# Turning merged column block 1 through DMA like blocks 0 and 2, with the Winograd input sums of the first output half split into their own generator

A Trainium2 kernel in Tile, reviewed for correctness before it was run.

## The reference

~~~python
import jax, jax.numpy as jnp
from jax import lax
import numpy as np
D_MODEL = 2048
BATCH = 1
SEQ = 256
DEPTH = 1
GDN_HEADS = 8
GDN_HEAD_DIM = 128
GDN_WIDTH = GDN_HEADS * GDN_HEAD_DIM
CONV_WIDTH = 4
GDN_CHUNK = 64
MOBA_HEADS = 8
MOBA_HEAD_DIM = 128
MOBA_WIDTH = MOBA_HEADS * MOBA_HEAD_DIM
MOBA_BLOCK = 256
MOBA_TOPK = 3
MOBA_QCHUNK = 128
NORM_EPS = 1e-6
NEG_INF = -1e30
SPLITS = (3 * GDN_WIDTH, GDN_WIDTH, GDN_HEADS, GDN_HEADS, 3 * MOBA_WIDTH, MOBA_WIDTH, D_MODEL, D_MODEL)
IN_WIDTH = 3 * GDN_WIDTH + GDN_WIDTH + 2 * GDN_HEADS + 3 * MOBA_WIDTH + MOBA_WIDTH + 2 * D_MODEL
kernel_name = "hybrid_gdn_moba_gated_merge"
def rms_norm(x, w):
    xf = x.astype(jnp.float32)
    y = xf * lax.rsqrt(jnp.mean(xf * xf, axis=-1, keepdims=True) + NORM_EPS)
    return (y * w.astype(jnp.float32)).astype(x.dtype)
def l2_normalize(x):
    return x * lax.rsqrt(jnp.sum(x * x, axis=-1, keepdims=True) + NORM_EPS)
def causal_depthwise_conv(x, w):
    K = w.shape[0]
    S = x.shape[1]
    xp = jnp.pad(x, ((0, 0), (K - 1, 0), (0, 0)))
    out = w[0] * xp[:, 0:S]
    for j in range(1, K):
        out = out + w[j] * xp[:, j:j + S]
    return out
def gated_delta_rule(q, k, v, beta, g):
    B, H, S, dk = q.shape
    dv = v.shape[-1]
    C = GDN_CHUNK
    N = S // C
    q = q * (dk ** -0.5)
    q = q.reshape(B, H, N, C, dk)
    k = k.reshape(B, H, N, C, dk)
    v = v.reshape(B, H, N, C, dv)
    beta = beta.reshape(B, H, N, C)
    g = jnp.cumsum(g.reshape(B, H, N, C), axis=-1)
    kb = k * beta[..., None]
    vb = v * beta[..., None]
    incl = jnp.tril(jnp.ones((C, C), dtype=bool))
    strict = jnp.tril(jnp.ones((C, C), dtype=bool), -1)
    decay = jnp.exp(jnp.where(incl, g[..., :, None] - g[..., None, :], NEG_INF))
    L = jnp.where(strict, jnp.einsum('bhnid,bhnjd->bhnij', kb, k) * decay, 0.0)
    eye = jnp.eye(C, dtype=jnp.float32)
    T = lax.linalg.triangular_solve(L + eye, jnp.broadcast_to(eye, L.shape), left_side=True, lower=True)
    u = jnp.einsum('bhnij,bhnje->bhnie', T, vb)
    w = jnp.einsum('bhnij,bhnjd->bhnid', T, kb * jnp.exp(g)[..., None])
    intra = jnp.where(incl, jnp.einsum('bhnid,bhnjd->bhnij', q, k) * decay, 0.0)
    qg = q * jnp.exp(g)[..., None]
    kdec = k * jnp.exp(g[..., -1:] - g)[..., None]
    g_last = jnp.exp(g[..., -1])
    xs = (jnp.moveaxis(qg, 2, 0), jnp.moveaxis(kdec, 2, 0), jnp.moveaxis(u, 2, 0),
          jnp.moveaxis(w, 2, 0), jnp.moveaxis(intra, 2, 0), jnp.moveaxis(g_last, 2, 0))
    def step(state, inp):
        qg_i, kd_i, u_i, w_i, a_i, gl_i = inp
        v_new = u_i - jnp.einsum('bhcd,bhde->bhce', w_i, state)
        o = jnp.einsum('bhcd,bhde->bhce', qg_i, state) + jnp.einsum('bhij,bhje->bhie', a_i, v_new)
        state = state * gl_i[..., None, None] + jnp.einsum('bhcd,bhce->bhde', kd_i, v_new)
        return state, o
    state0 = jnp.zeros((B, H, dk, dv), jnp.float32)
    _, o = lax.scan(step, state0, xs)
    return jnp.moveaxis(o, 0, 2).reshape(B, H, S, dv)
def moba_attention(q, k, v):
    B, S, H, d = q.shape
    NB = -(-S // MOBA_BLOCK)
    S_pad = NB * MOBA_BLOCK
    QC = MOBA_QCHUNK
    NQ = S // QC
    k_sel = min(MOBA_TOPK, NB)
    pad = ((0, 0), (0, S_pad - S), (0, 0), (0, 0))
    kp = jnp.pad(k, pad).reshape(B, NB, MOBA_BLOCK, H, d).transpose(0, 3, 1, 2, 4)
    vp = jnp.pad(v, pad).reshape(B, NB, MOBA_BLOCK, H, d).transpose(0, 3, 1, 2, 4)
    kmean = jnp.mean(kp.astype(jnp.float32), axis=3)
    qh = q.transpose(0, 2, 1, 3)
    gate = jnp.einsum('bhsd,bhnd->bhsn', qh.astype(jnp.float32), kmean)
    q_blk = jnp.arange(S) // MOBA_BLOCK
    fully_past = jnp.arange(NB)[None, :] < q_blk[:, None]
    gate = jnp.where(fully_past, gate, NEG_INF)
    _, idx = lax.top_k(gate, k_sel)
    q_steps = qh.reshape(B, H, NQ, QC, d).transpose(0, 2, 1, 3, 4).reshape(B * NQ, H, QC, d)
    idx_steps = idx.reshape(B, H, NQ, QC, k_sel).transpose(0, 2, 1, 3, 4).reshape(B * NQ, H, QC, k_sel)
    b_ids = jnp.repeat(jnp.arange(B, dtype=jnp.int32), NQ)
    c_ids = jnp.tile(jnp.arange(NQ, dtype=jnp.int32), B)
    scale = MOBA_HEAD_DIM ** -0.5
    hh = jnp.arange(H)[:, None, None]
    def step(args):
        qc, ic, b, c = args
        kb = kp[b]
        vb = vp[b]
        kg = kb[hh, ic]
        vg = vb[hh, ic]
        own = (c * QC) // MOBA_BLOCK
        ko = lax.dynamic_index_in_dim(kb, own, axis=1, keepdims=False)
        vo = lax.dynamic_index_in_dim(vb, own, axis=1, keepdims=False)
        s_past = jnp.einsum('hqd,hqjpd->hqjp', qc, kg, preferred_element_type=jnp.float32)
        s_past = s_past.reshape(H, QC, k_sel * MOBA_BLOCK)
        s_own = jnp.einsum('hqd,hpd->hqp', qc, ko, preferred_element_type=jnp.float32)
        t_abs = c * QC + jnp.arange(QC)
        slot_ok = jnp.arange(k_sel)[None, :] < (t_abs // MOBA_BLOCK)[:, None]
        slot_ok = jnp.broadcast_to(slot_ok[:, :, None], (QC, k_sel, MOBA_BLOCK)).reshape(QC, k_sel * MOBA_BLOCK)
        own_ok = (own * MOBA_BLOCK + jnp.arange(MOBA_BLOCK))[None, :] <= t_abs[:, None]
        mask = jnp.concatenate([slot_ok, own_ok], axis=-1)[None]
        s = jnp.concatenate([s_past, s_own], axis=-1) * scale
        p = jax.nn.softmax(jnp.where(mask, s, NEG_INF), axis=-1).astype(vg.dtype)
        p_past = p[..., :k_sel * MOBA_BLOCK].reshape(H, QC, k_sel, MOBA_BLOCK)
        p_own = p[..., k_sel * MOBA_BLOCK:]
        return (jnp.einsum('hqjp,hqjpd->hqd', p_past, vg)
                + jnp.einsum('hqp,hpd->hqd', p_own, vo))
    o = lax.map(step, (q_steps, idx_steps, b_ids, c_ids))
    return o.reshape(B, NQ, H, QC, d).transpose(0, 1, 3, 2, 4).reshape(B, S, H * d)
def hybrid_mixer(h, w_in, conv_w, a_log, dt_bias, gdn_norm_w, w_branch_a, w_branch_b, w_out):
    B, S, _ = h.shape
    proj = h @ w_in
    offsets = []
    acc = 0
    for n in SPLITS[:-1]:
        acc += n
        offsets.append(acc)
    gdn_qkv, gdn_z, gdn_b, gdn_a, moba_qkv, moba_z, gate_a, gate_b = jnp.split(proj, offsets, axis=-1)
    qkv = jax.nn.silu(causal_depthwise_conv(gdn_qkv, conv_w)).astype(jnp.float32)
    qa, ka, va = jnp.split(qkv, 3, axis=-1)
    to_heads = lambda t: t.reshape(B, S, GDN_HEADS, GDN_HEAD_DIM).transpose(0, 2, 1, 3)
    qa, ka, va = l2_normalize(to_heads(qa)), l2_normalize(to_heads(ka)), to_heads(va)
    beta = jax.nn.sigmoid(gdn_b.astype(jnp.float32)).transpose(0, 2, 1)
    g = (-jnp.exp(a_log.astype(jnp.float32))
         * jax.nn.softplus(gdn_a.astype(jnp.float32) + dt_bias.astype(jnp.float32))).transpose(0, 2, 1)
    oa = gated_delta_rule(qa, ka, va, beta, g).transpose(0, 2, 1, 3)
    oa = oa * lax.rsqrt(jnp.mean(oa * oa, axis=-1, keepdims=True) + NORM_EPS)
    za = gdn_z.astype(jnp.float32).reshape(B, S, GDN_HEADS, GDN_HEAD_DIM)
    oa = (oa * gdn_norm_w.astype(jnp.float32) * jax.nn.silu(za)).reshape(B, S, GDN_WIDTH).astype(h.dtype)
    u_a = oa @ w_branch_a
    qb, kb, vb = jnp.split(moba_qkv, 3, axis=-1)
    to_mh = lambda t: t.reshape(B, S, MOBA_HEADS, MOBA_HEAD_DIM)
    ob = moba_attention(to_mh(qb), to_mh(kb), to_mh(vb)).astype(h.dtype)
    ob = ob * jax.nn.silu(moba_z)
    u_b = ob @ w_branch_b
    merged = jax.nn.sigmoid(gate_a) * u_a + jax.nn.sigmoid(gate_b) * u_b
    return merged @ w_out
def setup_inputs(seed: int = 0) -> dict:
    key = jax.random.key(seed)
    ks = jax.random.split(key, 12)
    f32 = jnp.float32
    x = jax.random.normal(ks[0], (BATCH, SEQ, D_MODEL), f32)
    pre_norm_w = 1.0 + 0.05 * jax.random.normal(ks[1], (DEPTH, D_MODEL), f32)
    w_in = jax.random.normal(ks[2], (DEPTH, D_MODEL, IN_WIDTH), f32) * (D_MODEL ** -0.5)
    conv_w = jax.random.normal(ks[3], (DEPTH, CONV_WIDTH, 3 * GDN_WIDTH), f32) * (CONV_WIDTH ** -0.5)
    a_log = jnp.log(jax.random.uniform(ks[4], (DEPTH, GDN_HEADS), f32, minval=1.0, maxval=16.0))
    dt = jnp.exp(jax.random.uniform(ks[5], (DEPTH, GDN_HEADS), f32, minval=np.log(1e-3), maxval=np.log(1e-1)))
    dt_bias = dt + jnp.log(-jnp.expm1(-dt))
    gdn_norm_w = 1.0 + 0.05 * jax.random.normal(ks[6], (DEPTH, GDN_HEAD_DIM), f32)
    w_branch_a = jax.random.normal(ks[7], (DEPTH, GDN_WIDTH, D_MODEL), f32) * (GDN_WIDTH ** -0.5)
    w_branch_b = jax.random.normal(ks[8], (DEPTH, MOBA_WIDTH, D_MODEL), f32) * (MOBA_WIDTH ** -0.5)
    w_out = jax.random.normal(ks[9], (DEPTH, D_MODEL, D_MODEL), f32) * (D_MODEL ** -0.5)
    post_norm_w = 1.0 + 0.05 * jax.random.normal(ks[10], (DEPTH, D_MODEL), f32)
    return {"x": x, "pre_norm_w": pre_norm_w, "w_in": w_in, "conv_w": conv_w, "a_log": a_log,
            "dt_bias": dt_bias, "gdn_norm_w": gdn_norm_w, "w_branch_a": w_branch_a,
            "w_branch_b": w_branch_b, "w_out": w_out, "post_norm_w": post_norm_w}
def reference(x, pre_norm_w, w_in, conv_w, a_log, dt_bias, gdn_norm_w, w_branch_a, w_branch_b, w_out, post_norm_w):
    for l in range(DEPTH):
        h = rms_norm(x, pre_norm_w[l])
        y = hybrid_mixer(h, w_in[l], conv_w[l], a_log[l], dt_bias[l], gdn_norm_w[l],
                         w_branch_a[l], w_branch_b[l], w_out[l])
        x = x + rms_norm(y, post_norm_w[l])
    return x
_drawn_inputs = setup_inputs
def setup_inputs(seed=0):
    import zlib
    import numpy as np
    out = dict(_drawn_inputs(seed))
    spreads = {}
    factors = {}
    for name, (base, spread) in spreads.items():
        noise = np.random.default_rng([zlib.crc32(name.encode()), seed]).standard_normal(out[name].shape)
        drawn = base * np.exp(spread * noise) if base else spread * noise
        out[name] = __import__('jax').numpy.asarray(drawn.astype(out[name].dtype))
    for name, factor in factors.items():
        out[name] = (out[name] * factor).astype(out[name].dtype)
    return out
~~~

## The kernel before

This version passed the check below.

Parts that the change does not touch are left out, as marked.

~~~python
from contextlib import ExitStack
import concourse.bass as bass
import concourse.tile as tile
from concourse import mybir
from concourse.masks import make_identity
from concourse._compat import with_exitstack
F32 = mybir.dt.float32
F32R = mybir.dt.float32r
BF16 = mybir.dt.bfloat16
AF = mybir.ActivationFunctionType
ALU = mybir.AluOpType
AX = mybir.AxisListType
P = 128
EPS = 1e-6
NEG = -1e30
WARM = 2
WARM2 = 1
STATS = 1, 2, 4, 5
PG_WAIT = 3.5
PGT_WAIT = 1
D_WAIT = 6.5
SC_WAIT = 4
Q_WAIT = (1, 2)
QN_WAIT = 5
T_WAIT = (15, 2, 4, 4)
M_WAIT = 2
W_WAIT = 1
MT_WAIT = 6
MT_WAIT0 = (2.5, 3)
L_WAIT = 6.5
LT_WAIT = 2
LC_WAIT = 5.5
INV = (0.6, 2)
SLOW = 8
V_WAIT1 = 3
V_WAIT2 = 6.5
SV_WAIT = 1
# ... lines 38 to 42 left out
R_WAIT = 2
OT_WAIT = (4, 7)
# ... lines 45 to 48 left out
G_WAIT = (4, 6, 4, 4)
ORDER = (
# ... lines 51 to 62 left out
class Queue:
# ... lines 64 to 68 left out
    def tick(self):
        self.wait -= 0.5
        while self.items and self.wait <= 1e-6:
            try:
                self.wait += next(self.items[0])
# ... lines 74 to 96 left out
):
    nc = tc.nc
    B, S, D = x.shape
    NT = S // P
    KT = D // P
    H = a_log.shape[1]
    HD = gdn_norm_w.shape[1]
    GW = H * HD
    NTAP = conv_w.shape[1]
# ... lines 106 to 112 left out
    CQ, CK, CV, CZ = 0, GW, 2 * GW, 3 * GW
    CMQ = 4 * GW + 2 * H
    CMK, CMV, CMZ = CMQ + GW, CMQ + 2 * GW, CMQ + 3 * GW
    CGA = CMQ + 4 * GW
    CGB = CGA + D
    cst = ctx.enter_context(tc.tile_pool(name="cst", bufs=1))
    big = ctx.enter_context(tc.tile_pool(name="big", bufs=1))
    wraw = ctx.enter_context(tc.tile_pool(name="wraw", bufs=3))
    wspl = ctx.enter_context(tc.tile_pool(name="wspl", bufs=3))
    wk = ctx.enter_context(tc.tile_pool(name="wk", bufs=2))
    dram = ctx.enter_context(tc.tile_pool(name="dram", bufs=1, space=bass.MemoryType.DRAM))
    early = ExitStack()
    wf = early.enter_context(tc.tile_pool(name="wf", bufs=8))
    acc = ctx.enter_context(tc.tile_pool(name="acc", bufs=4, space=bass.MemoryType.PSUM))
    aux = ctx.enter_context(tc.tile_pool(name="aux", bufs=4, space=bass.MemoryType.PSUM))
    def acc_tile(name):
        return acc.tile([P, 512], F32, tag="acc", name=name)
    def aux_tile(name):
        return aux.tile([P, 512], F32, tag="aux", name=name)
# ... lines 132 to 144 left out
    NCV = 3 * GW // P
    nba = 2 * H
    ZG = (0, 348, 696, GW + nba)
    ZW, ZBA = ZG[3] - ZG[2], GW - ZG[2]
    nrow = cst.tile([KT, P], F32, name="nrow")
    rawk = [big.tile([P, KT // 2, 512], F32, tag=f"g{i}", name=f"rawf_k{i}") for i in range(2)]
    ones = cst.tile([P, P], F32, name="ones")
# ... lines 152 to 161 left out
    prow = big.tile([P, P], F32, tag="ga", name="prow")
    xall = big.tile([P, NT, D], F32, tag="u1", name="x")
# ... lines 164 to 171 left out
    ident = cst.tile([P, P], F32, name="ident")
    make_identity(nc, ident)
    rstd = cst.tile([P, NT], F32, name="rstd")
    epst = cst.tile([P, 1], F32, name="epst")
# ... lines 176 to 180 left out
    adrow = cst.tile([1, nba], F32, name="adrow")
    nc.sync.dma_start(adrow[:, :H], a_log)
    nc.sync.dma_start(adrow[:, H:], dt_bias)
    mask_t = cst.tile([P, P], F32, name="mask_t")
# ... lines 185 to 188 left out
    tri_u = cst.tile([P, P], F32, name="tri_u")
# ... lines 190 to 193 left out
    mask_m = cst.tile([P, 2 * P], F32, name="mask_m")
# ... lines 195 to 204 left out
    xps = [cst.tile([P, NTAP - 1 + S], F32, name=f"xp_{i}") for i in range(3)]
# ... lines 206 to 209 left out
    def split(raw, shape, name):
        splits[0] += 1
        pool = fourth[0] if fourth and splits[0] % 4 == 0 else wspl
        hi = pool.tile(shape, F32R, tag="hi", name=f"hi_{name}")
        lo = pool.tile(shape, F32R, tag="lo", name=f"lo_{name}")
# ... lines 215 to 217 left out
    ncol = cst.tile([P, KT], F32, name="ncol")
    hT = Halves(*(big.tile([P, KT // 2, 2 * S], F32R, tag=f"hT{i}", name=f"hT_{i}") for i in range(2)))
    ssx = cst.tile([P, NT, 4], F32, name="ssx")
# ... lines 221 to 228 left out
    def turned(c, pt):
        hi = wspl.tile([P, 2, 512], F32R, tag="hi", name=f"hi_k0_{c}")
        lo = wspl.tile([P, 2, 512], F32R, tag="lo", name=f"lo_k0_{c}")
# ... lines 232 to 251 left out
    def stats(c):
        cs = slice(c * 512, (c + 1) * 512)
        for t in range(NT):
            j0 = wk.tile([P, 512], BF16, tag="jy", name=f"jx_{c}_{t}")
# ... lines 256 to 263 left out
    nrstd = cst.tile([P, NT], F32, name="nrstd")
    qscale = cst.tile([P, NT], F32, name="qscale")
    dgs = [wf.tile([P, P], F32, tag="f256", name=f"dg_{t}") for t in range(NT)]
# ... lines 267 to 310 left out
    rrow = cst.tile([P, S], F32, name="rrow")
# ... lines 312 to 315 left out
    pcol = cst.tile([P, P], F32, name="pcol")
# ... lines 317 to 320 left out
    nad = cst.tile([P, nba], F32, name="nad")
    nc.vector.tensor_copy(nad, pcp[:, P : P + nba])
    na, dtb = nad[:, :H], nad[:, H:]
    def proj_t(col, name):
        pts = [acc_tile(f"a_{name}_{m}") for m in range(2)]
        for kb in range(2):
            raw = wraw.tile([P, 8, 256], F32, tag="raw", name=f"raw_{name}_{kb}")
# ... lines 328 to 343 left out
    def proj_n(w, col, stat, nk, name, width=512, bank=acc_tile):
        pts = [bank(f"a_{name}_{t}")[:, :width] for t in range(NT)]
        for kb in range(nk // 4):
            raw = wraw.tile([P, 4, width], F32, tag="raw", name=f"raw_{name}_{kb}")
# ... lines 348 to 360 left out
    beta = cst.tile([P, NT, H], F32, name="beta")
    gcol = cst.tile([P, NT, H], F32, name="gcol")
    gx = cst.tile([P, H], F32, name="gx")
    dec = big.tile([P, H, 3 * P], F32, tag="u1", name="dec")
# ... lines 365 to 367 left out
    def decays():
        pbt = [pt[:, ZBA:ZW] for pt in pzg]
        zz = cst.tile([P, NT, H], F32, name="zz")
        sp = cst.tile([P, NT, H], F32, name="sp")
# ... lines 372 to 401 left out
        grs = cst.tile([nba, P], F32, name="grs")
        nc.vector.tensor_copy(grs, pgt[0:nba, :P])
        g_d = dram.tile([nba, P], F32, name="g_d")
        nc.gpsimd.dma_start(g_d, grs)
        grow = big.tile([P, NT, H, P], F32, tag="z0", name="grow")
# ... lines 407 to 433 left out
        one = wk.tile([P, 2], F32, tag="mx", name="one")
        pin(nc.vector.memset(one, 1.0))
        identity.append(big.tile([P, 16, 64], F32, tag="tv", name="tv"))
# ... lines 437 to 452 left out
    def halves(pt, name):
        y = wf.tile([P, S], F32, tag="f256", name=f"y_{name}")
# ... lines 455 to 473 left out
    HG = H // 2
    gsl, gvt = [], []
    for g in range(2):
        gt = big.tile([P, HG * 6 * P + NT * HG * P], F32, tag=f"g{g}", name=f"gdn_{g}")
# ... lines 478 to 483 left out
    nrm = cst.tile([P, 2, NT, H], F32, name="nrm")
    ssk, ssq = nrm[:, 0], nrm[:, 1]
    cj = cst.tile([P, NT, H], F32, name="cj")
    sk = cst.tile([P, NT, H], F32, name="sk")
    ssoo = cst.tile([P, NT, H], F32, name="ssoo")
    fo = cst.tile([P, NT, H], F32, name="fo")
    l_d = dram.tile([4, H, 64, 64], F32, name="l_d")
    t_d = dram.tile([4, H, 64, 64], F32, name="t_d")
    sc_left = [H]
    def score_pair(h, kT, qT):
        kqs = []
        for m in range(2):
            kq = big.tile([P, 2, 2 * S], F32R, tag=("tt", "tw")[m], name=f"kq_{h + m}")
# ... lines 497 to 505 left out
        d = dram.tile([4, P, P], F32, name=f"q_d_{h}")
# ... lines 507 to 519 left out
    def query_norms():
# ... lines 521 to 523 left out
        for g in range(2):
# ... lines 525 to 532 left out
            for p in range(2):
                back = backs[p].rearrange("p (i m t c) -> p m t i c", i=4, m=2, t=NT)
                for m in range(2):
                    h = 4 * g + 2 * p + m
                    for t in range(NT):
                        jq = wk.tile([P, P], BF16, tag="jq", name=f"jq_{h}_{t}")
                        pin(
                            nc.scalar.activation(
                                jq.rearrange("p (i c) -> p i c", i=4),
                                back[:, m, t],
                                AF.Square,
                                accum_out=ssq[:, t, h : h + 1],
# ... lines 545 to 547 left out
    def scores(h, kq):
        p1 = aux_tile(f"s1_{h}")
        p2 = aux_tile(f"s2_{h}")
        for t, pt in enumerate((p1.rearrange("p (a n) -> p a n", a=2), p2[:, :S].rearrange("p (a n) -> p a n", a=2))):
            for i, (a, b) in enumerate(((0, 0), (0, S), (S, 0))):
                mm(pt, kq[:, 0, a + t * P : a + (t + 1) * P], kq[:, :, b + t * P : b + S], start=(i == 0), stop=(i == 2))
        yield 0.5
        jk = wk.tile([P, P], BF16, tag="jk", name=f"jk_{h}")
# ... lines 556 to 581 left out
        sc_left[0] -= 1
        if not sc_left[0]:
            nc.scalar.activation(sk, ssk, AF.Sqrt, bias=epst)
        yield 1
    def lazily(make):
        made = []
        def get():
            if not made:
                made.append(make())
            return made[0]
        return get
    def zm_tile():
        assert not decaying
        return big.tile([P, H // 2, NT, 2 * P], F32, tag="z0", name="zm")
    z_tiles = {
        "zg": lazily(lambda: big.tile([P, NT, GW], F32, tag="z2", name="zg")),
# ... lines 598 to 611 left out
    def silu_gate(n, c):
        c0, c1 = (ZG[c], ZG[c + 1]) if n == "zg" else (c * 512, (c + 1) * 512)
        silu_out(n, c0, c1, proj_n(w_in, {"zg": CZ, "zm": CMZ}[n] + c0, hT, KT, f"{n}{c}", c1 - c0))
    kTs = [[] for _ in range(H // 2)]
# ... lines 616 to 631 left out
    def inverse():
        lc = big.tile([P, 64, 64], F32, tag="u1", name="lc")
        (tv,) = identity
        tw = big.tile([P, 16, 64], F32, tag="tw", name="tw")
        rows = [slice(16 * r, 16 * r + 16) for r in range(4)]
        yield 0.5
        for js in rows:
            nc.gpsimd.dma_start(lc[0:32, js], l_d.rearrange("b h j i -> (b h) j i")[:, js])
        def copy(r, g, write=nc.scalar.copy):
            pin(write(lc[32 * g : 32 * g + 32, rows[r]], lc[0:32, rows[r]]))
        yield LC_WAIT
        copy(0, 1)
        for g in (2, 3):
            copy(0, g, nc.vector.tensor_copy)
        for j in range(63):
            if j < 48 and j % 16 in (4, 7, 10):
                copy(j // 16 + 1, (j % 16 - 1) // 3)
            n, r = j // 4 + 1, 63 - j
            pin(
# ... lines 651 to 656 left out
            )
            pin(nc.vector.tensor_tensor(tv[:, :n, j + 1 :], tv[:, :n, j + 1 :], tw[:, :n, :r], op=ALU.subtract))
            yield INV[after[0] > 0]
        for g in range(4):
# ... lines 661 to 664 left out
            )
        while vq.items or v_left[0]:
            yield 0.5
        for t, tag in enumerate(("tt", "tw")):
            tl = big.tile([P, H, P], F32, tag=tag, name=f"inv_{t}")
# ... lines 670 to 676 left out
        tmp = big.tile([P, NT, H, 64], F32, tag="tv", name="tmp")
# ... lines 678 to 681 left out
        for t in range(NT):
            pin(nc.vector.transpose(tmp[lo_, t], inv[t][lo_, :, 0:64]))
            nc.scalar.copy(tmp[b1, t, :, b0], tmp[b0, t, :, b1])
            nc.scalar.copy(tmp[b0, t, :, b1], xps[0][b0, 0:1].unsqueeze(2).to_broadcast([32, H, 32]))
        yield LT_WAIT
        pb = blocks("ltl")
        for t in range(NT):
            for h in range(H):
                mm(pb[t][hi_, h, :], sl(h)[lo_, t * 4 * P + 64 : t * 4 * P + 128], tmp[lo_, t, h], start=True, stop=True)
            nc.scalar.copy(tmp[hi_, t], pb[t][hi_])
        yield SV_WAIT
        pb = blocks("tlt")
# ... lines 694 to 698 left out
    def written(blocks, name, writer=nc.gpsimd):
        n = blocks.shape[1] // 4
        d = dram.tile([4, P, n], F32, name=f"{name}_d")
        pin(writer.dma_start(d.rearrange("i (r j) x -> (i r) (j x)", j=4), blocks))
        return d
    def read_back(d, back):
        return pin(nc.gpsimd.dma_start(back.rearrange("p (i x) -> p i x", i=4), d.rearrange("i k x -> k i x")))
    def moved(blocks, back, name, writer=nc.gpsimd):
        return read_back(written(blocks, name, writer), back)
    def v_tok(h, vTs):
        yield V_WAIT1
        tl = big.tile([P, 2, 4 * P], F32, tag="tt", name=f"vx_{h}")
# ... lines 711 to 714 left out
        yield V_WAIT2
        while sc_left[0]:
            yield 1
        back = tl[:, 1].rearrange("p (i m t c) -> p t m i c", i=4, m=2, t=NT)
        for t in range(NT):
            pin(
                nc.vector.tensor_tensor(
                    gvt[h // HG][:, t, h % HG : h % HG + 2, :].rearrange("p m (i c) -> p m i c", i=4),
                    back[:, t],
                    sk[:, t, h : h + 2].unsqueeze(2).unsqueeze(3).to_broadcast([P, 2, 4, 32]),
                    op=ALU.mult,
# ... lines 726 to 748 left out
    def v_feat(g, x):
        back = yield from by_feature(f"v{g}", x, ga_[:, 1])
        yield C_WAIT2
        for p in range(2):
            h = 4 * g + 2 * p
            after[0] = SLOW
            vTs = [wf.tile([P, S], F32, tag="f256", name=f"y_v{h + m}") for m in range(2)]
            for m in range(2):
                conv_silu(vTs[m], 2 * H + h + m, turned=back[:, 2 * p + m])
                yield C_WAIT3
            vq.add(v_tok(h, vTs))
            v_left[0] -= 1
    ga_ = big.tile([P, D // 512, NT, 512], F32, tag="ga", name="ga")
# ... lines 762 to 764 left out
    def free_tile(shape, dtype, tag, name):
        gq.drain()
        return big.tile(shape, dtype, tag=tag, name=name)
    gb_tile = lazily(lambda: free_tile([P, D // 512, NT, 512], F32, "g1", "gb"))
    obs = []
    def ob_tile():
        while not obs:
            gq.tick()
        return obs[0]
    def gate_place(n, c, t):
        return ga(c, t) if n == "ga" else gb_tile()[:, c, t, :]
    def sigmoid_gate(n, col, c):
        pts = proj_n(w_in, col + c * 512, hT, KT, f"{n}{c}")
# ... lines 778 to 804 left out
    def product(a, raw, banks, first, name):
        for u in range(2):
            hi, lo = split(raw[:, 2 * u : 2 * u + 2, :], [P, 2, 512], f"{name}_{u}")
            for kk in range(2):
                k = 2 * u + kk
                for (ah, al), pt, new in zip(a, banks, first):
                    mm(pt, ah[:, k], hi[:, kk, :], start=(new and k == 0), stop=False, skip_group_check=True)
                    mm(pt, ah[:, k], lo[:, kk, :], start=False, stop=False, skip_group_check=True)
                    mm(pt, al[:, k], hi[:, kk, :], start=False, stop=(k == 3), skip_group_check=True)
# ... lines 814 to 819 left out
    def load(w, h, c, name):
        raw = wraw.tile([P, 4, 512], F32, tag="raw", name=f"raw_{name}{c}_{h}")
        nc.sync.dma_start(raw, w[h * 512 : (h + 1) * 512, c * 512 : (c + 1) * 512].rearrange("(k p) c -> p k c", p=P))
        return raw
    def seven(quarter, s_, tq, w, c, banks, name, fill=lambda i: None, done=lambda b: None):
# ... lines 825 to 827 left out
        fill(0)
        while not (formed and s_):
            for q in (dq, sq, iq, wq, mq):
                q.tick()
        product([s_[0]], tq[0], [c12], [True], f"{name}p5")
        nc.scalar.copy(c11, c21)
        product([s_[1]], tq[1], [c21], [False], f"{name}p6")
        dq.add(steps(lambda: nc.scalar.copy(s5, c12), lambda: nc.vector.tensor_tensor(c12, s5, c21, op=ALU.subtract)))
        nc.gpsimd.dma_start(tq[1], block(w, c, 1, 0), accum_op=ALU.add)
        fill(1)
        dq.drain()
        product([quarter(0, 1)], load(w, 1, c, name), [c11], [False], f"{name}p2")
        product([s_[2]], tq[2], [c21], [False], f"{name}p7")
        dq.add(steps(lambda: nc.vector.tensor_tensor(c22, s5, c21, op=ALU.subtract), lambda: done(c11)))
        fill(2)
        product([s_[3]], load(w, 1, c + 1, name), [c12], [False], f"{name}p3")
        dq.drain()
        dq.add(steps(lambda: done(c12), lambda: done(c22)))
# ... lines 846 to 857 left out
    def branch_pair(i):
        c = 2 * i
        while not oas:
            sq.tick()
            gq.tick()
        if i:
            bq.drain()
        if not fourth:
            aq.drain()
            early.close()
            fourth.append(ctx.enter_context(tc.tile_pool(name="wx", bufs=1)))
# ... lines 869 to 874 left out
        def beside(j):
            if j == 3:
                if i == 0:
                    z = [z_tile(k, "ua2") for k in range(3)]
                    prepare(z, wa, 2, (0, 1, 2))
                else:
                    gb23 = gb_tile()[:, 2:4].rearrange("p c t n -> p (c t) n")
                    prepare((gb23, z_tile(0, "ub"), z_tile(2, "ub")), wb, 0, (0, 2, 1))
            gate(j)
        seven(quarters(oaT[0]), oas, tqs[-1], wa, c, (c11, c12, c21, c22), f"ua{c}", fill=beside, done=done)
        if i == 1:
            iq.add(input_sums())
    def gate_beside(n, g, col):
        quarter = quarters(hT)
# ... lines 889 to 896 left out
    def z_tile(i, name):
        return big.tile([P, 4, 512], F32, tag=f"z{i}", name=f"tq_{name}_{i}")
    iq = Queue()
    extra.append(iq)
    ob_sums = []
    def sum_tiles(name):
        tls = [big.tile([P, 2, 4, P], F32R, tag=tg, name=f"{name}_{tg}") for tg in ("tt", "tw", "tv")]
        last = [wk.tile([P, 4, P], F32R, tag="s", name=f"{name}4_{p}") for p in ("hi", "lo")]
        return [tl[:, 0] for tl in tls] + last[:1], [tl[:, 1] for tl in tls] + last[1:]
    def input_sums():
        hi, lo = sum_tiles("obs")
        l = big.tile([P, 4, 4, P], F32, tag="z1", name="obs_f")
# ... lines 909 to 913 left out
        def less(o, a, b):
            nc.vector.tensor_tensor(l[o], l[a], l[b], op=ALU.subtract)
        def part(i):
            nc.scalar.copy(hi[i], l[i])
            nc.vector.tensor_tensor(lo[i], l[i], hi[i].bitcast(F32), op=ALU.subtract)
        yield 2
        whole(2, 1, 0)
# ... lines 921 to 936 left out
        part(3)
        ob_sums.extend(zip(hi, lo))
    def solve():
        def step(t, which):
            for g in range(2):
                ps = aux_tile(f"sv_{t}_{which}_{g}")
                p3 = ps.rearrange("p (h e) -> p h e", e=P)
                for hh in range(4):
                    h = g * 4 + hh
                    o_ = slice(hh * P, (hh + 1) * P)
                    w = inv[t][:, h, :] if which == 0 else sl(h)[:, P : 2 * P]
                    mm(ps[:, o_], w, vt(0 if which else t, h), start=True, stop=True)
                if which == 0:
                    nc.scalar.copy(gvt[g][:, t], p3)
                else:
                    nc.vector.tensor_tensor(gvt[g][:, 1], gvt[g][:, 1], p3, op=ALU.subtract)
        def normed(t, oz):
            pso = [aux_tile(f"so_{t}_{g}") for g in range(2)]
            for g, ps in enumerate(pso):
                for hh in range(4):
                    h = g * 4 + hh
                    o_ = slice(hh * P, (hh + 1) * P)
                    if t == 0:
                        mm(ps[:, o_], sl(h)[:, 2 * P : 3 * P], vt(0, h), start=True, stop=True)
                    else:
                        mm(ps[:, o_], sl(h)[:, 3 * P : 4 * P], vt(0, h), start=True, stop=False)
                        mm(ps[:, o_], sl(h)[:, 5 * P : 6 * P], vt(1, h), start=False, stop=True)
            for g, ps in enumerate(pso):
                for hh in range(4):
                    h = g * 4 + hh
                    jq = wk.tile([P, P], BF16, tag="jq", name=f"jo_{t}_{h}")
# ... lines 968 to 992 left out
        def halved(hi, lo, x):
            hi, lo = (y.rearrange("p h (i y) -> p h i y", i=4) for y in (hi, lo))
            pin(nc.scalar.copy(hi, x))
            pin(nc.vector.tensor_tensor(lo, x, hi.bitcast(F32), op=ALU.subtract))
        backs = [ga_[:, 3 - t].rearrange("p t n -> p (t n)") for t in range(NT)]
        def turned(t, oz):
            blocks = big.tile([P, H * P], F32, tag=("tt", "tv")[t], name=f"ot_{t}")
# ... lines 1000 to 1005 left out
        def turned_outputs():
            while scored[0] < H // 2:
                yield 0.5
            oT = big.tile([P, H, 2 * S], F32R, tag="u1", name="oaT")
            oaT[0] = oT
            a = {}
            for t in range(NT):
                whole_t = backs[t].rearrange("p (i h y) -> p h i y", i=4, h=H)
                for g in range(2):
# ... lines 1015 to 1017 left out
                    yield (0.5, 1.5)[g > t]
            nc.vector.tensor_tensor(a[1, 1], a[1, 0], a[1, 1], op=ALU.subtract)
            nc.vector.tensor_tensor(a[1, 0], a[0, 0], a[1, 0], op=ALU.subtract)
            yield 0.5
            nc.vector.tensor_tensor(a[0, 0], a[1, 1], a[0, 0], op=ALU.subtract)
            nc.vector.tensor_tensor(a[0, 1], a[0, 1], a[0, 0], op=ALU.add)
            yield 0.5
            sums = [None] * 4
            for i, o, tag in ((0, (1, 1), "tt"), (2, (1, 0), "tw"), (1, (0, 0), "tv"), (3, (0, 1), None)):
                if tag:
                    tl = big.tile([P, 2, 4, P], F32R, tag=tag, name=f"oas_{i}")
                    sums[i] = tl[:, 0], tl[:, 1]
                else:
                    sums[i] = [wk.tile([P, 4, P], F32R, tag="s", name=f"oas_{i}_{n}") for n in ("hi", "lo")]
                halved(*sums[i], a[o])
                yield 0.5 if i in (0, 2) else 1
            oas.extend(sums)
        while vq.items or v_left[0]:
            yield 1
        for t, which in ((0, 0), (0, 1), (1, 0)):
            step(t, which)
            yield SV_WAIT
        ozs = [big.tile([P, 2, HG, P], F32, tag=tg, name=f"oz_{t}") for t, tg in enumerate(("tv", "tw"))]
# ... lines 1041 to 1043 left out
        obs.append(big.tile([P, H, 2 * S], F32R, tag="g0", name="obT"))
        tg = big.tile([P, 2, 4, 512], F32, tag="g1", name="tq_g")
        tz = big.tile([P, 4, 512], F32, tag="z2", name="tq_z")
        tq = tg[:, 0], tg[:, 1], tz
        prepare(tq, wa, 0, (0, 2, 1))
        while scored[0] < H // 2 - 1:
            yield 0.5
        yield OT_WAIT[0]
# ... lines 1052 to 1058 left out
    mv = big.tile([P, NT, GW], F32, tag="z1", name="mv")
# ... lines 1060 to 1069 left out
    def attend(h, qTs, kTs):
        yield A_WAIT1[h // 2]
        while h >= HG and not recurred[0]:
            yield 0.5
        ss, mxs, sms = [], [], []
        for m in range(2):
# ... lines 1076 to 1080 left out
            s = wk.tile([P, 3 * P], F32, tag="s", name=f"s_{h + m}")
            mx = wk.tile([P, 2], F32, tag="mx", name=f"mx_{h + m}")
            sm = wk.tile([P, 2], F32, tag="sm", name=f"sm_{h + m}")
# ... lines 1084 to 1097 left out
        yield A_WAIT2
        for s, sm in zip(ss, sms):
            nc.scalar.activation(s[:, 0:P], s[:, 0:P], AF.Copy, scale=sm[:, 0:1])
            nc.scalar.activation(s[:, P:], s[:, P:], AF.Copy, scale=sm[:, 1:2])
        yield 0.5
        while h < HG and to_weigh.items:
            yield 0.5
        blocks = spare[:, : 6 * P]
# ... lines 1106 to 1109 left out
        d = written(blocks, f"pT_{h}", nc.scalar)
        while to_weigh.items:
            yield 0.5
        back = wk.tile([P, 6 * P], F32, tag="pT", bufs=1, name=f"pT_{h}")
        read_back(d, back)
        pT = back.rearrange("p (j m b r) -> p m b j r", j=4, m=2, b=3)
        attended[0] += 2
        to_weigh.add(weigh_values(h, pT))
    def weigh_values(h, pT):
        yield A_WAIT3[h // 2]
        while mv_left[h // 4]:
            yield 0.5
        gate = zm()[:, h // 2].rearrange("p t x -> p (t x)").rearrange("p (j m t r) -> p m t j r", j=4, m=2, t=NT)
# ... lines 1123 to 1131 left out
    def split_attention(h, om):
        yield A_WAIT4[h // HG]
        while not obs:
            yield 0.5
        obT = obs[0]
        for m in range(2):
            hi, lo = (obT[:, h + m, c0 : c0 + S].rearrange("p (t j r) -> p t j r", t=NT, j=4) for c0 in (0, S))
            nc.scalar.copy(hi, om[:, m])
            nc.vector.tensor_tensor(lo, om[:, m], hi.bitcast(F32), op=ALU.subtract)
        yield 0.5
    zq = Queue()
# ... lines 1143 to 1151 left out
    def attention(c):
        for p in range(0 if c else H // 2):
            zq.add(turned_gate(p))
        for n, col in (("mq", CMQ), ("mk", CMK)):
            pts = proj_n(w_in, col + c * 512, hT, KT, f"{n}{c}")
            if n == "mq":
                x = ga_[:, 3]
            elif c == 0:
                x = ga_[:, 0]
            else:
                x = big.tile([P, NT, 512], F32, tag="u1", name="x_mk1")
            for t in range(NT):
                scale = rstd[:, t : t + 1] if n == "mk" else 1.0
                nc.scalar.activation(x[:, t], pts[t], AF.Copy, scale=scale)
            cq.add(features(c, n, x))
    mqs = {}
    def features(c, n, x):
        back = yield from by_feature(f"{n}{c}", x, ga_[:, 2])
        yield (C_WAIT5 if n == "mq" else C_WAIT4)[c]
        for m in range(4):
            h = 4 * c + m
            if n == "mq":
                mqs[h] = wf.tile([P, S], F32, tag="f256", name=f"y_mq{h}")
                pin(nc.scalar.copy(mqs[h].rearrange("p (t i c) -> p t i c", t=NT, i=4), back[:, m]))
            elif m % 2:
                aq.add(attend(h - 1, [mqs[h - 1], mqs[h]], [back[:, m - 1], back[:, m]]))
    merged = []
    wq = Queue()
    extra.append(wq)
    def weighted(c, pb, wait=1):
        yield wait
        for t in range(NT):
            nc.vector.tensor_tensor(gb_tile()[:, c, t, :], gb_tile()[:, c, t, :], pb[t], op=ALU.mult)
            yield 0.5
        for t in range(NT):
            nc.vector.tensor_tensor(ga(c, t), ga(c, t), gb_tile()[:, c, t, :], op=ALU.add)
            yield 0.5
        merged.append(c)
# ... lines 1190 to 1201 left out
    for blk in ORDER:
# ... lines 1203 to 1215 left out
        elif n == "ua":
            branch_pair(c)
        else:
            sigmoid_gate(n, {"ga": CGA, "gb": CGB}[n], c)
    gq.drain()
    def ready(cond):
        while not cond():
            for q in (dq, sq, iq, wq, mq, uq):
                q.tick()
    sigmoid_gate("gb", CGB, 1)
    bb = [acc_tile(f"a_ub0_{n}") for n in ("11", "12", "21", "22")]
    ready_halves = []
    def weighted_half(b):
        i = next(i for i in range(4) if bb[i] is b)
        c, t = i % 2, i // 2
        nc.vector.tensor_tensor(gb_tile()[:, c, t, :], gb_tile()[:, c, t, :], b, op=ALU.mult)
        nc.vector.tensor_tensor(ga(c, t), ga(c, t), gb_tile()[:, c, t, :], op=ALU.add)
        ready_halves.append(c)
        if ready_halves.count(c) == 2:
            merged.append(c)
    ob = quarters(ob_tile())
    seven(ob, ob_sums, tqs[-1], wb, 0, bb, "ub", fill=gate_beside("gb", 2, CGB), done=weighted_half)
    prepare([z_tile(i, "y") for i in (1, 0, 2)], wo, 0, (0, 2, 1))
    mT = [big.tile([P, KT // 2, 2 * S], F32R, tag="u1", name="mT_0")]
    SH, SL = sum_tiles("sum")
    def freed(i):
        return gb_tile()[:, i // 2, i % 2, :]
    back0 = gb_tile()[:, 0].rearrange("p t n -> p (t n)").rearrange("p (i t q y) -> p t q i y", i=4, t=NT, q=4)
    sf = [back0[:, t] for t in range(NT)]
    sf += [freed(i).rearrange("p (k i y) -> p k i y", k=4, i=4) for i in (2, 3)]
    y_sums, turned_blocks = [], []
    def merge(c):
        while c not in merged:
            yield 0.5
        yield M_WAIT
        p3s = []
        for t in range(NT):
            pt = aux_tile(f"mt_{c}_{t}")
            for q in range(4):
                tr(pt[:, q * P : (q + 1) * P], ga(c, t)[:, q * P : (q + 1) * P], ident)
            p3s.append(pt.rearrange("p (k n) -> p k n", n=P))
        for t, p3 in enumerate(p3s):
            ks = slice(4 * (c % 2), 4 * (c % 2) + 4)
            hi = mT[c // 2][:, ks, t * P : (t + 1) * P]
            lo = mT[c // 2][:, ks, S + t * P : S + (t + 1) * P]
            nc.scalar.copy(hi, p3)
            nc.vector.tensor_tensor(lo, p3, hi.bitcast(F32), op=ALU.subtract)
            yield 0.5
        turned_blocks.append(c)
        if c == 1:
            while 0 not in turned_blocks:
                yield 0.5
            p3s = [p3.rearrange("p k (i y) -> p k i y", i=4) for p3 in p3s]
            nc.vector.tensor_tensor(sf[2], sf[1], p3s[1], op=ALU.subtract)
            yield 0.5
            nc.vector.tensor_tensor(sf[3], sf[2], sf[0], op=ALU.subtract)
            yield 0.5
            nc.vector.tensor_tensor(sf[1], sf[0], sf[1], op=ALU.subtract)
            yield 0.5
            nc.vector.tensor_tensor(sf[0], p3s[0], sf[3], op=ALU.add)
            for i, j in enumerate((2, 3, 1, 0)):
                yield 1
                hi, lo = (x[i].rearrange("p k (i y) -> p k i y", i=4) for x in (SH, SL))
                nc.scalar.copy(hi, sf[j])
                nc.vector.tensor_tensor(lo, sf[j], hi.bitcast(F32), op=ALU.subtract)
            y_sums.extend(zip(SH, SL))
    uq = Queue()
    extra.append(uq)
    mt_read = []
    def merge_turned(c):
        while c not in merged:
            yield 0.5
        blocks = gb_tile()[:, c].rearrange("p t n -> p (t n)")
        to = blocks.rearrange("p (j t q y) -> p t j q y", j=4, t=NT, q=4)
        for t in range(NT):
            pin(nc.vector.transpose(to[:, t], ga(c, t).rearrange("p (q r j) -> p j q r", q=4, j=4)))
        d = written(blocks, f"mt_{c}", nc.scalar)
        if c == 0:
            yield MT_WAIT0[0]
        mt_read.append(read_back(d, blocks))
        back = blocks.rearrange("p (i t q y) -> p t q i y", i=4, t=NT, q=4)
        while not mT[c // 2 :]:
            yield 0.5
        yield MT_WAIT if c else MT_WAIT0[1]
        for t in range(NT):
            hi, lo = (
                mT[c // 2][:, 0:4, n + t * P : n + (t + 1) * P].rearrange("p q (i y) -> p q i y", i=4) for n in (0, S)
            )
            pin(nc.scalar.copy(hi, back[:, t]))
            pin(nc.vector.tensor_tensor(lo, back[:, t], hi.bitcast(F32), op=ALU.subtract))
            yield 0.5
        turned_blocks.append(c)
    uq.add(merge_turned(0))
    mq.add(merge(1))
    branch(2)
    uq.add(merge_turned(2))
    sigmoid_gate("gb", CGB, 3)
    root = wk.tile([P, 1], F32, tag="rstd", name="root")
    pin(nc.scalar.activation(root, epst, AF.Sqrt))
    while not merged[1:]:
        wq.tick()
    mT.append(big.tile([P, KT // 2, 2 * S], F32R, tag="hT0", name="mT_1"))
    first_half, second_half = quarters(mT[0]), quarters(mT[1])
    banks = [acc_tile(f"a_y0_{n}") for n in ("11", "12", "21", "22")]
    pb = [aux_tile(f"a_ub3_{t}") for t in range(NT)]
    def beside_first(i):
        if i < 2:
            product([ob(0, i), ob(1, i)], load(wb, i, 3, "ub"), pb, [i == 0] * 2, f"ub3_{i}")
        if i == 1:
            wq.add(weighted(3, pb))
            mq.add(merge(3))
            spare = big.tile([P, 2, 4, 512], F32, tag="hT1", name="tq_y2")
            ga01 = ga_[:, 0:2].rearrange("p c t n -> p (c t) n")
            tq_next.extend((spare[:, 0], ga01, spare[:, 1]))
            with tc.issue_after(mt_read[1].ins):
                fetch(tq_next, wo, 2, (0, 2, 1))
    tq_next = []
    seven(first_half, y_sums, tqs[-1], wo, 0, banks, "y", fill=beside_first)
    postw = big.tile([P, D], F32, tag="z2", name="postw")
    nc.gpsimd.dma_start(postw, post_norm_w.broadcast_to([P, D]))
    yw = [big.tile([P, D], F32, tag=f"z{1 - t}", name=f"yw_{t}") for t in range(NT)]
    ssy_ = cst.tile([P, NT, 4], F32, name="ssy")
    ssy = [ssy_[:, t] for t in range(NT)]
    def weigh(c, t, pt, i=None, c0=0, width=512):
        jy = wk.tile([P, 512], BF16, tag="jy", name=f"jy_{c}_{t}_{c0}")[:, :width]
        cs = slice(c * 512 + c0, c * 512 + c0 + width)
        i = c if i is None else i
        pin(nc.scalar.activation(jy, pt, AF.Square, accum_out=ssy[t][:, i : i + 1]))
        pin(nc.vector.tensor_tensor(yw[t][:, cs], pt, postw[:, cs], op=ALU.mult))
    def so_far(t, first=None):
        rb = wk.tile([P, 2], F32, tag="mx", name=f"rb_{t}_{first is None}")[:, 0:1]
        if first is None:
            pin(nc.vector.tensor_reduce(rb, ssy[t][:, 0:3], axis=AX.X, op=ALU.add))
            pin(nc.vector.tensor_scalar(rb, rb, 1.0 / D, EPS, op0=ALU.mult, op1=ALU.add))
        else:
            pin(nc.vector.scalar_tensor_tensor(rb, ssy[t][:, 0:1], 1.0 / D, first, op0=ALU.mult, op1=ALU.add))
        return rb
    def finish(t, rb):
        rs = wk.tile([P, 1], F32, tag="rstd", name=f"rs_{t}")
        pin(nc.scalar.activation(rs, ssy[t][:, 3:4], AF.Sqrt, bias=rb, scale=1.0 / D))
        pin(nc.vector.reciprocal(rs, rs))
        begin = 0
        for i, (c0, c1) in enumerate(((0, 128), (128, 640), (640, 1216), (1216, 1792), (1792, D))):
            cs = slice(c0, c1)
            pin(
# ... lines 1361 to 1364 left out
            if t == 1 or i in (2, 4):
                cs = slice(begin, c1)
                begin = c1
                (nc.scalar if t == 1 and i % 2 else nc.sync).dma_start(of[t * P : (t + 1) * P, cs], yw[t][:, cs])
    def rest(c, h, pts):
        product([second_half(t, h) for t in range(NT)], load(wo, 2 + h, c, "y"), pts, [False, False], f"y{c}_{h}")
    parts = []
    def last_parts(kb):
        raw = load(wo, kb, 3, "y")
        tl = big.tile([P, 2, 2, 2, 512], F32R, tag=("g0", "hT1")[kb - 2], name=f"keep_{kb}")
        for u in range(2):
            hi, lo = tl[:, u, 0], tl[:, u, 1]
            pin(nc.scalar.copy(hi, raw[:, 2 * u : 2 * u + 2, :]))
            pin(nc.vector.tensor_tensor(lo, raw[:, 2 * u : 2 * u + 2, :], hi.bitcast(F32), op=ALU.subtract))
            parts.append((hi, lo))
    ready(lambda: 2 in turned_blocks and 3 in turned_blocks)
    formed.clear()
    sq.add(weight_sums(tq_next, wo, 2, 0))
    c11, c22 = pb
    c21, c12 = (aux_tile(f"a_y2_{n}") for n in ("21", "12"))
    def beside_second(i):
        if i == 0:
            rest(0, 1, (banks[0], banks[2]))
        elif i < 3:
            rest(1, i - 1, (banks[1], banks[3]))
        else:
            last_parts(2)
        if i == 1:
            for t in range(NT):
                weigh(0, t, banks[2 * t])
    rest(0, 0, (banks[0], banks[2]))
    seven(first_half, y_sums, tq_next, wo, 2, (c11, c12, c21, c22), "y", fill=beside_second)
    hx = big.tile([P, NT, D], F32, tag="u1", name="hx")
    for t in range(NT):
# ... lines 1399 to 1414 left out
    c22b = acc_tile("a_y22b")
    nc.scalar.copy(c22b[:, 256:], c22[:, 256:])
    last(0, c12, 0, 512)
    weigh(3, 0, c12)
# ... lines 1419 to 1425 left out
_INS = ["x", "pre_norm_w", "w_in", "conv_w", "a_log", "dt_bias", "gdn_norm_w", "w_branch_a", "w_branch_b", "w_out", "post_norm_w"]
_OUTS = [((1, 256, 2048), "float32")]
def kernel(**inputs):
# ... lines 1429 to 1435 left out
    for name in _INS:
        a = _np.ascontiguousarray(inputs[name])
        arrays[f"in_{name}_dram"] = a
        args.append(nc.dram_tensor(f"in_{name}_dram", a.shape, _mybir.dt.from_np(a.dtype), kind="ExternalInput").ap())
    for i, (shape, dtype) in enumerate(_OUTS):
        dt = _mybir.dt.from_np(_np.dtype(dtype))
        args.append(nc.dram_tensor(f"out_{i}_dram", shape, dt, kind="ExternalOutput").ap())
    with _tile.TileContext(nc) as tc:
        hybrid_layer(tc, *args)
    r = _run(nc, [arrays], core_ids=[0])
# ... lines 1446 to 1448 left out
~~~

## The change

The change takes merged block 1 off the TensorE transpose path and sends it through `merge_turned`, so that it is turned by 32×32 vector transposes and a DRAM round trip, as blocks 0 and 2 already are. This frees PE time and two aux PSUM banks in front of the first `wo` product. The four operand sums for `seven` move into `merged_sums`, which reads both turned blocks from the `gb` tile and forms the sums in place. The queues, waits and the `mt_read` index are adjusted to suit.

~~~diff
--- before.py
+++ after.py
@@ -1237,13 +1237,11 @@
     seven(ob, ob_sums, tqs[-1], wb, 0, bb, "ub", fill=gate_beside("gb", 2, CGB), done=weighted_half)
     prepare([z_tile(i, "y") for i in (1, 0, 2)], wo, 0, (0, 2, 1))
     mT = [big.tile([P, KT // 2, 2 * S], F32R, tag="u1", name="mT_0")]
     SH, SL = sum_tiles("sum")
-    def freed(i):
-        return gb_tile()[:, i // 2, i % 2, :]
-    back0 = gb_tile()[:, 0].rearrange("p t n -> p (t n)").rearrange("p (i t q y) -> p t q i y", i=4, t=NT, q=4)
-    sf = [back0[:, t] for t in range(NT)]
-    sf += [freed(i).rearrange("p (k i y) -> p k i y", k=4, i=4) for i in (2, 3)]
+    def turned_back(c):
+        back = gb_tile()[:, c].rearrange("p t n -> p (t n)")
+        return back.rearrange("p (i t q y) -> p t q i y", i=4, t=NT, q=4)
     y_sums, turned_blocks = [], []
     def merge(c):
         while c not in merged:
             yield 0.5
@@ -1261,25 +1259,26 @@
             nc.scalar.copy(hi, p3)
             nc.vector.tensor_tensor(lo, p3, hi.bitcast(F32), op=ALU.subtract)
             yield 0.5
         turned_blocks.append(c)
-        if c == 1:
-            while 0 not in turned_blocks:
-                yield 0.5
-            p3s = [p3.rearrange("p k (i y) -> p k i y", i=4) for p3 in p3s]
-            nc.vector.tensor_tensor(sf[2], sf[1], p3s[1], op=ALU.subtract)
-            yield 0.5
-            nc.vector.tensor_tensor(sf[3], sf[2], sf[0], op=ALU.subtract)
-            yield 0.5
-            nc.vector.tensor_tensor(sf[1], sf[0], sf[1], op=ALU.subtract)
-            yield 0.5
-            nc.vector.tensor_tensor(sf[0], p3s[0], sf[3], op=ALU.add)
-            for i, j in enumerate((2, 3, 1, 0)):
-                yield 1
-                hi, lo = (x[i].rearrange("p k (i y) -> p k i y", i=4) for x in (SH, SL))
-                nc.scalar.copy(hi, sf[j])
-                nc.vector.tensor_tensor(lo, sf[j], hi.bitcast(F32), op=ALU.subtract)
-            y_sums.extend(zip(SH, SL))
+    def merged_sums():
+        while not (0 in turned_blocks and 1 in turned_blocks):
+            yield 0.5
+        (a, b), (c, d) = ([x[:, t] for t in range(NT)] for x in map(turned_back, range(2)))
+        nc.vector.tensor_tensor(d, b, d, op=ALU.subtract)
+        yield 0.5
+        nc.vector.tensor_tensor(b, a, b, op=ALU.subtract)
+        yield 0.5
+        nc.vector.tensor_tensor(a, d, a, op=ALU.subtract)
+        yield 0.5
+        nc.vector.tensor_tensor(c, c, a, op=ALU.add)
+        sums = c, b, d, a
+        for i, j in enumerate((2, 3, 1, 0)):
+            yield 1
+            hi, lo = (x[i].rearrange("p k (i y) -> p k i y", i=4) for x in (SH, SL))
+            nc.scalar.copy(hi, sums[j])
+            nc.vector.tensor_tensor(lo, sums[j], hi.bitcast(F32), op=ALU.subtract)
+        y_sums.extend(zip(SH, SL))
     uq = Queue()
     extra.append(uq)
     mt_read = []
     def merge_turned(c):
@@ -1289,15 +1288,15 @@
         to = blocks.rearrange("p (j t q y) -> p t j q y", j=4, t=NT, q=4)
         for t in range(NT):
             pin(nc.vector.transpose(to[:, t], ga(c, t).rearrange("p (q r j) -> p j q r", q=4, j=4)))
         d = written(blocks, f"mt_{c}", nc.scalar)
-        if c == 0:
+        if c < 2:
             yield MT_WAIT0[0]
         mt_read.append(read_back(d, blocks))
-        back = blocks.rearrange("p (i t q y) -> p t q i y", i=4, t=NT, q=4)
+        back = turned_back(c)
         while not mT[c // 2 :]:
             yield 0.5
-        yield MT_WAIT if c else MT_WAIT0[1]
+        yield MT_WAIT if c == 2 else MT_WAIT0[1]
         for t in range(NT):
             hi, lo = (
                 mT[c // 2][:, 0:4, n + t * P : n + (t + 1) * P].rearrange("p q (i y) -> p q i y", i=4) for n in (0, S)
             )
@@ -1305,9 +1304,10 @@
             pin(nc.vector.tensor_tensor(lo, back[:, t], hi.bitcast(F32), op=ALU.subtract))
             yield 0.5
         turned_blocks.append(c)
     uq.add(merge_turned(0))
-    mq.add(merge(1))
+    iq.add(merge_turned(1))
+    mq.add(merged_sums())
     branch(2)
     uq.add(merge_turned(2))
     sigmoid_gate("gb", CGB, 3)
     root = wk.tile([P, 1], F32, tag="rstd", name="root")
@@ -1326,9 +1326,9 @@
             mq.add(merge(3))
             spare = big.tile([P, 2, 4, 512], F32, tag="hT1", name="tq_y2")
             ga01 = ga_[:, 0:2].rearrange("p c t n -> p (c t) n")
             tq_next.extend((spare[:, 0], ga01, spare[:, 1]))
-            with tc.issue_after(mt_read[1].ins):
+            with tc.issue_after(mt_read[2].ins):
                 fetch(tq_next, wo, 2, (0, 2, 1))
     tq_next = []
     seven(first_half, y_sums, tqs[-1], wo, 0, banks, "y", fill=beside_first)
     postw = big.tile([P, D], F32, tag="z2", name="postw")
~~~

## The check

The check is the build for the chip, then a run in the instruction-level simulator with its race detector on. The run must end, and the outputs must be finite and agree with the reference within bounds. The ways it can end:

A. it passes
B. a data race: two accesses to the same memory (SBUF, PSUM or DRAM) that nothing orders, a PSUM bank conflict among them
C. a semaphore race: a wait that different increments can meet, or an increment or clear that is not ordered with a wait and can change what the wait sees
D. deadlock or hang: instructions wait on each other for ever, whether the build finds the cycle, the simulator stops, or the run times out
E. NaN or inf turns up in an output or on the way
F. wrong values: finite, but they differ from the reference by more than the check allows
G. a read of memory that was never written or still holds another tile's data, or an access out of bounds
H. the build refuses the kernel: no space, an operand or instruction that the hardware rules do not allow, or a check of the builder such as low-precision accumulation
I. the chip stops the program with an error

## The review, before the run

**Destination of block 1 in `mT[0]` (highest risk).** `mT_0` is `[P, KT // 2, 2 * S]`, that is `[128, 8, 512]`. Its eight k slices are two merged blocks of four slices each.

Before the change, block 1 went through `merge(1)`, which used `ks = slice(4 * (c % 2), 4 * (c % 2) + 4)`, so it wrote slices 4..7. It now goes through `merge_turned(1)`, whose store is an unchanged context line: `mT[c // 2][:, 0:4, n + t * P : n + (t + 1) * P]`. For c = 1 this is `mT[0][:, 0:4, ...]`, the slices that c = 0 fills. The hard-coded `0:4` was right for c = 0 and c = 2, the only earlier callers.

Writers of `mT_0` after the change:
- `merge_turned(0)` writes slices 0..3, hi and lo, t = 0 and 1.
- `merge_turned(1)` writes the same slices 0..3 again.
- `merge(3)` and `merge_turned(2)` write `mT[1]`.
- Nothing shown writes slices 4..7.

Readers: `first_half = quarters(mT[0])` goes into `seven(first_half, y_sums, ...)`. There `product([quarter(0, 1)], load(w, 1, c, name), ...)` pairs with rows 512..1023 of `wo`, so it needs k slices 4..7 for tokens 0..127. A seven-product scheme also needs the (1, 1) quarter, from the same slices.

The slot has tag `u1`, last held by `oaT`, which has the same shape. The unwritten half of `mT_0` therefore still holds `oaT`'s bytes. The simulator refuses such a read. Tile's ordering cannot help, because there is no write to order against. Even without that refusal, slices 0..3 would hold block 1 wherever block 0 is expected.

**Sums algebra.** With a = A11, b = A21, c = A12, d = A22, the code gives d = b−d, b = a−b, a = d−a, c = c+a. `sums = c, b, d, a` matches the old `sf[0..3]`, and the order (2, 3, 1, 0) is kept. Safe.

**In-place sums over `gb[:, 0:2]`.** `turned_blocks.append(c)` comes after the hi/lo splits are traced, and `merged_sums` waits for both blocks. The overwrites therefore follow the reads, and Tile orders them. The old code already used `gb[:, 1]` as scratch. Safe.

**Views.** `turned_back(c)` gives `p t q i y`, and `x[:, t]` is `[P, 4, 4, 32]`. That matches `SH`/`SL` after their rearrange and is the same pattern the old `sf[0]` and `sf[1]` used. Safe.

**Reuse of `gb[:, 1]` as blocks.** `weighted_half` finishes both t of c = 1 before `merged.append(1)`, and `merge_turned(1)` waits for `c not in merged`. Safe.

**`mt_read[2]`.** `fill(1)` runs after p5 and p6, which need `y_sums`, so both blocks 0 and 1 have been read back by then. `merge_turned(2)` sits behind block 0 in `uq`, as before, and its read was already expected there as `mt_read[1]`. The index shift is right.

**Queues.** `iq` is empty once `ob_sums` is full, and it is ticked in the `seven` wait loop. `mq` holds `merged_sums` and later `merge(3)`. `uq` is not ticked in that loop, but block 0 depended on it in the same way before. No new build-time stall is visible.

**PSUM.** `merge(1)` no longer takes two aux banks, so pressure falls. No new cross-engine bank pair appears.

**DRAM.** `mt_1_d` is a new tile. Its write and read-back pass through Tile's dependency tracking. Safe.

**Numerics.** The fp32 turn is exact, and the hi/lo split is unchanged.

The place that deserves the least trust is the `0:4` in `merge_turned`'s store. The first symptom should be the matmul reading `quarter(0, 1)` of `mT_0`.

A 3%, B 1%, C 0.5%, D 2%, E 5%, F 6%, G 81%, H 1%, I 0.5%

Forecast: G

## The result

The version read memory that it had not written, or went out of bounds.

~~~text
RuntimeError: Attempt to read data for sbuf tensor mT_0_5492 (id: 777) accessed memory that's potentially conflicting with
  - oaT_4247 (line 1009, id: 568)
~~~

## The repair

A later version passed the same check. Against the failing version:

~~~diff
--- before.py
+++ after.py
@@ -1292,19 +1292,19 @@
         if c < 2:
             yield MT_WAIT0[0]
         mt_read.append(read_back(d, blocks))
         back = turned_back(c)
         while not mT[c // 2 :]:
             yield 0.5
         yield MT_WAIT if c == 2 else MT_WAIT0[1]
         for t in range(NT):
             hi, lo = (
-                mT[c // 2][:, 0:4, n + t * P : n + (t + 1) * P].rearrange("p q (i y) -> p q i y", i=4) for n in (0, S)
+                mT[c // 2][:, 4 * (c % 2) : 4 * (c % 2) + 4, n + t * P : n + (t + 1) * P].rearrange("p q (i y) -> p q i y", i=4) for n in (0, S)
             )
             pin(nc.scalar.copy(hi, back[:, t]))
             pin(nc.vector.tensor_tensor(lo, back[:, t], hi.bitcast(F32), op=ALU.subtract))
             yield 0.5
         turned_blocks.append(c)
     uq.add(merge_turned(0))
     iq.add(merge_turned(1))
     mq.add(merged_sums())
     branch(2)
~~~

## Why

**The fault.** The change moves merged block 1 from `merge` to `merge_turned`. The two functions address their destination differently. `merge` selects the slices by block: `ks = slice(4 * (c % 2), 4 * (c % 2) + 4)`, which is 4..7 for c = 1. `merge_turned` has fixed slices in `mT[c // 2][:, 0:4, n + t * P : n + (t + 1) * P]`. Its callers before the change were c = 0 and c = 2, and for both of them 0..3 is correct. The new call `iq.add(merge_turned(1))` makes c odd for the first time. The store is an unchanged context line of the diff.

**The arithmetic.** `mT_0` is `[P, KT // 2, 2 * S]`. With D = 2048 that is `[128, 8, 512]`, eight k slices, four for each merged block. After the change, both c = 0 and c = 1 have `c // 2 == 0` and write `mT[0][:, 0:4, ...]`, with the hi half in columns 0..255 and the lo half in 256..511. No shown line writes slices 4..7 of `mT_0`.

**How the message comes about.** `mT_0` has tag `u1` in the pool `big`, which has `bufs=1`. `turned_outputs` allocates `oaT` under the same tag as `[P, H, 2 * S]`, also `[128, 8, 512]`. By the file's line count, that allocation is line 1009, the line the message names. `mT_0` later takes the slot and writes only its first four slices, so the other four still belong to `oaT`.

The first `seven` call on `wo` is `seven(first_half, y_sums, ...)` with `first_half = quarters(mT[0])`. Inside it, `product([quarter(0, 1)], load(w, 1, c, name), ...)` pairs a quarter of `mT_0` with `wo` rows 512..1023. Those rows belong to k slices 4..7. The read meets `oaT`'s bytes and the simulator refuses it.

**What the fault does not reach.** `merged_sums` takes its operands from the `gb` tile through `turned_back`, where each block has its own place. Products that use `y_sums` therefore do not depend on the wrong slices. Only products that take a quarter of `mT_0` directly do.

**The repair.** Its one changed line replaces `0:4` by `4 * (c % 2) : 4 * (c % 2) + 4`. For c = 0 and c = 2 this is still 0..3. For c = 1 it is 4..7. Every slice of `mT_0` is then written by its own block, and block 1 no longer collides with block 0. This cures the fault, because the missing data is now in place. It does not merely initialise the bytes that the checker complained about. The later version passed with the rest of the diff intact: `merged_sums`, the waits `c < 2` and `c == 2`, the `iq` queue and `mt_read[2]`. None of those lines had to change for the version to pass; the `iq` call only brought the odd c to the fixed slice.

**Not settled.** The message names the tensor and not the instruction. The definition of `quarters` and parts of `seven` are left out, so `quarter(0, 1)` as the first offending read is inferred from the weight rows it is paired with. Which of the two blocks would have ended in slices 0..3 depends on how the `uq` and `iq` generators interleave. No run shows it.

## On a chip

Yes, by the code: half of `mT_0` is never filled, so on a chip the matmuls would take whatever that slot held, most likely `oaT`'s old values. Slices 0..3 would also get two blocks. The output would then most likely be finite but wrong, and nothing in the code shown would report it; this was not run on a chip.

## The review in hindsight

The forecast was right, and so was the cause. The deciding step was to evaluate an unchanged line for the new argument: "For c = 1 this is `mT[0][:, 0:4, ...]`, the slices that c = 0 fills." Listing every writer of `mT_0` then showed that slices 4..7 had none. Following tag `u1` back to `oaT` named the tensor that the message reports.

One sentence goes further than the code shown: "slices 0..3 would hold block 1 wherever block 0 is expected". That takes it that `merge_turned(1)` stores last and that readers of block 0 come after it. The two generators sit in different queues, `iq` and `uq`, and their interleaving was not counted out. The forecast does not rest on this, because the unwritten half alone is enough for the refusal.

The algebra of `merged_sums`, the shift to `mt_read[2]` and the reuse of the `gb` blocks were cleared. The repaired version passed with all of them unchanged.

## What to carry to other kernels

When a helper is called with a new index, evaluate every index expression in its body for that value, unchanged lines included. A constant slice such as `0:4` may be right only for the values used so far. When work moves from one routine to another, compare the destination range of each, then list the writers of the whole tile and check that together they cover every slice that is read. In a slot shared by tag, a part left unwritten can still hold an earlier tile's bytes.
